# A change to a kernel

A Trainium2 kernel in raw Bass. Each change is traced through the code before it is run; then its result is given, and at the end why.

## The inputs

From the reference program:

~~~python
D_MODEL = 2048
BATCH = 1
SEQ = 256
DEPTH = 2
CHUNK = 64
Q_BLOCK = 128
NORM_EPS = 1e-6
A_HEADS = 8
A_HEAD_DIM = 128
IDX_HEADS = 16
IDX_DIM = 64
TOPK_MAX = 256
POOL_WINDOWS = (2, 4, 8, 16)
POOL_GROUP = 256
POOL_WIDTH = POOL_GROUP * len(POOL_WINDOWS)
C_HEADS = 8
Q_LORA = 512
KV_LORA = 256
QK_NOPE = 128
QK_ROPE = 64
V_HEAD = 128
ROPE_THETA = 10000.0
LRU_WIDTH = 1024
LRU_BLOCKS = 8
LRU_CONV = 4
LRU_C = 8.0
D_FF = 4096
FFN_CONV = 3
A_WIDTH = A_HEADS * A_HEAD_DIM
AB_IN = 3 * A_WIDTH + IDX_HEADS * IDX_DIM + IDX_DIM + IDX_HEADS + POOL_WIDTH
AB_OUT = A_WIDTH + POOL_WIDTH
CD_IN = Q_LORA + KV_LORA + QK_ROPE + 2 * LRU_WIDTH
CD_OUT = C_HEADS * V_HEAD + LRU_WIDTH
N_EVEN = (DEPTH + 1) // 2
N_ODD = DEPTH // 2
D_MIX = D_MODEL
N_GROUPS = 4
GROUP_W = D_MIX // N_GROUPS
HEAD_DIM = 128
N_HEADS = GROUP_W // HEAD_DIM
DIFF_QK_DIM = HEAD_DIM // 2
MOBA_BLOCK = 256
MOBA_TOPK = 3
MOBA_Q_CHUNK = 64
GLA_DK = HEAD_DIM // 2
GLA_DV = HEAD_DIM
GLA_RANK = 16
def setup_inputs(seed=0):
    out = dict(first_inputs(seed))
    for name, value in second_inputs(seed + 1).items():
        if name != "x":
            out[name + "_2"] = value
    return out
def setup_inputs(seed=0):
    import zlib
    import numpy as np
    out = dict(_drawn_inputs(seed))
    spreads = {}
    factors = {'q_norm_g': 4.454,
     'kv_norm_g': 3.309,
     'lru_ba': 5.176,
     'norm_g_2': 4.965,
     'fox_fb_2': 64.0,
     'diff_lam_2': 8.0,
     'diff_norm_g_2': 8.0,
     'gla_ba_2': 7.293,
     'gla_norm_g_2': 8.0,
     'final_norm_g_2': 7.681}
    for name, (base, spread) in spreads.items():
        noise = np.random.default_rng([zlib.crc32(name.encode()), seed]).standard_normal(out[name].shape)
        drawn = base * np.exp(spread * noise) if base else spread * noise
        out[name] = jnp.asarray(drawn.astype(out[name].dtype))
    for name, factor in factors.items():
        out[name] = (out[name] * factor).astype(out[name].dtype)
    return out
~~~

## The kernel

This version passes the check below. Parts that the changes do not touch are left out, as marked.

~~~python
import concourse.bass as bass
from concourse import mybir
from contextlib import ExitStack
import numpy as np
P = 128
T = 256
KT = 16
D_MODEL = KT * P
UB = 8
RAW = 4
SPLIT = 4
BANKS = 4
FF_T = 32
EPS = 1e-6
# ... lines 15 to 25 left out
    at, out = 0, {}
    for name, width in parts:
# ... lines 28 to 31 left out
VO, TO = offsets(VEC), offsets(TAB)
AB_QI, AB_MISC, AB_Q, AB_K, AB_U, AB_V, AB_WI = 0, 8, 9, 17, 25, 33, 33
AB_POOL, AB_SEL, AB_ACC, AB_KI = 42, 58, 60, 62
# ... lines 35 to 38 left out
Z_MISC, Z_GQ, Z_GK, Z_FQ, Z_FK, Z_DQ, Z_DK, Z_MQ, Z_MK, Z_G, Z_V = 0, 1, 3, 5, 9, 13, 17, 21, 25, 29, 45
# ... lines 40 to 42 left out
        self.first_norm = first_norm
        self.run = run
        self.index = index
        self.windows = windows
        self.pool = pool
        self.attend = attend
        self.attended = attended
        self.post_norm = post_norm
        self.mixer_cd = mixer_cd
        self.queries = queries
        self.lru = lru
        self.first_heads = first_heads
        self.last_heads = last_heads
        self.hybrid = hybrid
        self.last_gate = last_gate
        self.finish = finish
def program(nc, xT, pos, w, vec, tab, out, n_units):
# ... lines 60 to 62 left out
    with ctx:
        def sb(name, shape, dt=f32):
            return ctx.enter_context(nc.sbuf_tensor(name, shape, dt))
        with nc.sbuf_tensor("BIGR", [P, 64, T], f32r) as BIGR:
            pass
        BIG = sb("BIG", [P, 64, T])
        X = sb("X", [P, KT, T])
        H = sb("H", [P, 2, KT, T], f32r)
        HHI, HLO = H[:, 0], H[:, 1]
        with nc.sbuf_tensor("MR", [P, KT, T], f32r) as MR:
            pass
        M = sb("M", [P, KT, T])
# ... lines 75 to 77 left out
        V = sb("V", [P, VO["all"]])
        TB = sb("TB", [P, TO["all"]])
        TM = sb("TM", [P, 12, T])
        SMALL = sb("SMALL", [P, 64])
        RS = sb("RS", [P, T])
        BANK = [ctx.enter_context(nc.psum_tensor(f"BANK{b}", [P, 512], f32)) for b in range(8)]
        sems = {}
        def sem(name):
            if name not in sems:
                sems[name] = ctx.enter_context(nc.semaphore(name))
            return sems[name]
        def vcol(name, c):
            return V[:, bass.ds(c + VO[name], 1)]
        def tcol(name, n, at=0):
            return TB[:, TO[name] + at:TO[name] + at + n]
        ident, ones = tcol("ident", P), tcol("ones", P)
        def step_no(counts, name, n=1):
            counts[name] = counts.get(name, 0) + n
            return counts[name]
        class Run:
            def __init__(self, n, blocks, form, src, kind, dst=0, last=False, wide=False):
# ... lines 99 to 104 stand in the diff
        RUN_V = Run(8, KT, "q", "H", "q", AB_V)
        RUN_POOLED, RUN_HEADS = Run(16, UB, "f", "POOLED", "part"), Run(16, UB, "f", "HEADS", "m")
# ... lines 107 to 190 left out
        def head_small(what, h, at, n=1):
            return small(SM + 12 * (h % 2) + {"negmax": 0, "sums": 4, "recips": 8}[what] + at, n)
        def turned_flat(h):
# ... lines 194 to 200 stand in the diff
            def __init__(self, n, blocks, form, hi, lo):
                self.n, self.blocks, self.form, self.hi, self.lo = n, blocks, form, hi, lo
            def ends_unit(self, m):
                return (self.last(m) + 1) * self.blocks % UB == 0
            def last(self, m):
                return m | 1 if self.form == "v" else m
        def short_wait(eng, c, r, u0, m):
            if r.ends_unit(m):
                eng.wait_ge(sem("unit_used"), u0 + (r.last(m) + 1) * r.blocks // UB)
            else:
                eng.wait_ge(sem("short_out"), step_no(c, "short_out"))
# ... lines 212 to 216 left out
        FIRST_HEADS, LAST_HEADS = (Short(16, 4, "f", lambda m, k, at=at: HHI[:, at + k, :],
# ... lines 218 to 225 left out
        GROUPS = ("gla", "fox", "diff", "moba")
        GROUP_OUT = {"gla": Z_GQ, "fox": Z_FQ, "diff": Z_DQ, "moba": Z_MQ}
# ... lines 228 to 255 left out
        def tick(c):
            if c.get("side"):
                next(c["side"], None)
# ... lines 259 to 269 left out
        DIAG, DIAG_NEW = M[:, 12, :], M[:, 13, :]
        def blocks(tile2, odd, B):
            return tile2.rearrange("p i (m e r) -> p i m e r", e=2, r=B)[:, :, :, odd, :]
        def groups(eng, c, r, step, beside=None, led=0):
            if beside or r.n < BANKS or r.form == "q" or c.get("side"):
                beside = beside or iter(())
                for m in range(led, r.n):
                    step(m // BANKS, m % BANKS)
                    next(beside, None)
# ... lines 279 to 285 stand in the diff
            if full > first:
                with eng.Fori(first, full) as i:
                    for j in range(BANKS):
# ... lines 289 to 294 stand in the diff
            return [BANK[(o0 + 2 * (quad % 2) + t) % BANKS] for t in (0, 1)]
        def whole(parts):
# ... lines 297 to 306 left out
        def _(sp):
            for u in range(RAW):
                sp.dma_start(RING[u][:, :], w[u]).then_inc(sem(f"loaded{u}"), 16)
            with sp.Fori(1, n_units // RAW) as i:
                for s in range(RAW):
                    sp.wait_ge(sem("lo_done"), i * RAW + s - (RAW - 1))
                    sp.dma_start(RING[s][:, :], w[i * RAW + s]).then_inc(sem(f"loaded{s}"), 16)
            for u in range(n_units // RAW * RAW, n_units):
# ... lines 315 to 324 stand in the diff
            mm = nc.tensor.matmul
            def product(bank, s, kk, hi, lo, start, stop):
# ... lines 327 to 358 left out
            def lead(r, u0, o0):
                banks = lead_banks(o0)
                pe.wait_ge(sem("bank_free"), o0)
                for h in range(UB):
# ... lines 363 to 365 left out
                    for kk, o in order:
# ... lines 367 to 372 left out
                        else:
                            last = product(banks[o], (u0 + h) % SPLIT, block, HHI[:, k, :], HLO[:, k, :], *ends)
                        if k == KT - 1 and o < BANKS - 1:
# ... lines 376 to 400 stand in the diff
                u0, o0 = begin(c, r.units, r.n)
                led = BANKS if c.get("lead") else 0
                upo = r.blocks // UB
# ... lines 404 to 408 left out
                if r.src == "HID":
                    hid = step_no(c, "hid", FF_T) - FF_T
# ... lines 411 to 417 stand in the diff
                            step_v(i, j)
                        return
# ... lines 420 to 422 left out
                    for h in range(upo):
                        at = u0 + j * upo + h
                        pe.wait_ge(sem("lo_done"), i * (BANKS * upo) + (at + 1))
                        for kk in range(UB):
# ... lines 427 to 442 left out
                            else:
                                last = product(BANK[(o0 + j) % BANKS], at % SPLIT, kk, *src(k), *ends)
# ... lines 445 to 452 stand in the diff
                        pe.wait_ge(sem("bank_free"), o - (BANKS - 1))
                    for h in range(2 * upo):
                        at = u0 + (j - 1) * upo + h
                        pe.wait_ge(sem("lo_done"), i * (BANKS * upo) + (at + 1))
                        for kk in range(0, UB, 2):
                            k = (h * UB + kk) // 2
                            last = product_v([BANK[(o0 + j - 1 + t) % BANKS] for t in (0, 1)], at % SPLIT, kk, *src(k),
                                             k == 0, k == r.blocks - 1)
# ... lines 461 to 467 stand in the diff
                    pe.wait_ge(sem("bank_free"), o0 + m - (BANKS - 1))
                    if r.form == "v":
                        b0 = (m - 1) * r.blocks
                        if b0 % UB == 0:
                            pe.wait_ge(sem("lo_done"), u0 + b0 // UB + 1)
                        for k in range(r.blocks):
                            last = product_v([BANK[(o0 + m - 1 + t) % BANKS] for t in (0, 1)], (u0 + b0 // UB) % SPLIT,
                                             b0 % UB + 2 * k, r.hi(m, k), r.lo(m, k), k == 0, k == r.blocks - 1)
                    else:
                        for k in range(r.blocks):
                            b = m * r.blocks + k
                            if b % UB == 0:
                                pe.wait_ge(sem("lo_done"), u0 + b // UB + 1)
                            if ready and m == 0:
                                ready(k)
                            last = product(BANK[(o0 + m) % BANKS], (u0 + b // UB) % SPLIT, b % UB,
                                           r.hi(m, k), r.lo(m, k), k == 0, k == r.blocks - 1)
                    if r.ends_unit(m):
                        last.then_inc(sem("unit_used"), 1)
# ... lines 487 to 501 stand in the diff
                for n in range(32):
                    t, h = divmod(n, 16)
# ... lines 504 to 524 left out
                        mm(BANK[7][:, 0:T], ones, TM[:, k, :], start=k == 0, stop=k == n - 1).then_inc(sem("summed"), 1)
# ... lines 526 to 685 left out
            schedule(Engine(
# ... lines 687 to 690 left out
                last_heads=lambda: short(LAST_HEADS, head_ready(4)),
                hybrid=hybrid, last_gate=lambda l: drain_side(c), finish=sums))
        @block.scalar
        def _(act):
            c = {}
            A = nc.scalar.activation
            def high(at, i, per):
                if isinstance(i, int) and i * per + at >= n_units:
                    return
                act.wait_ge(sem(f"loaded{at % RAW}"), i * (per * 16 // RAW) + 16 * (at // RAW + 1))
                if least(i) * per + at >= SPLIT:
# ... lines 702 to 711 stand in the diff
                for quarter in range(4):
                    act.dma_start(X[:, 4 * quarter:4 * quarter + 4, :], xT[:, 4 * quarter:4 * quarter + 4, :])\
                       .then_inc(sem(f"x_in{quarter}"), 16)
# ... lines 715 to 752 stand in the diff
            def run(r, beside=None, l=0):
                u0, o0 = begin(c, r.units, r.n)
# ... lines 755 to 761 stand in the diff
                led = BANKS if c.get("lead") else 0
# ... lines 763 to 775 stand in the diff
                        A(M[:, i * BANKS + j, :], bank[:, 0:T], ACT.Copy).then_inc(sem("bank_free"), 1)
                    elif r.kind == "v" and j % 2:
# ... lines 778 to 786 left out
                    elif r.kind in ("m", "add"):
                        if not isinstance(i, int) or i:
                            act.wait_ge(sem("sq_added"), i * BANKS + (15 * e + j - 3))
                        act.wait_ge(sem("bank_free"), i * BANKS + (o0 + j + 1))
                        k = i * BANKS + j
                        A(TM[:, j, :], (M if r.kind == "m" else X)[:, k, :], ACT.Square).then_inc(sem("sq_done"), 1)
                        if r.kind == "add" and r.last:
                            A(M[:, k, :], X[:, k, :], ACT.Identity, scale=vcol("final", k)).then_inc(sem("gained"), 1)
                        elif r.kind == "add":
# ... lines 796 to 803 stand in the diff
                    if r.wide:
                        act.wait_ge(sem("y_scaled"), i * BANKS + (2 * p0 + j + 1))
                    else:
                        act.wait_ge(sem("bank_free"), i * BANKS + (o0 + j + 1))
                    if j % 2 == 0 and least(i) * 2 + p0 + j // 2 >= 2:
                        act.wait_ge(sem("gated"), i * 2 + (p0 + j // 2 - 1))
                    A(TM[:, j, :], TM[:, 8 + j, :], ACT.Identity, scale=vcol("ffn_w", i * BANKS + (192 * r.dst + 128 + j)),
                      bias=vcol("ffn_b", i * BANKS + (64 * r.dst + j))).then_inc(sem("tap"), 1)
                def gelu(i, j):
                    pair = i * 2 + (p0 + j // 2)
                    act.wait_ge(sem("conv"), i * (2 * BANKS) + 2 * (2 * p0 + j + 1))
# ... lines 815 to 840 stand in the diff
                    t = n // 16
# ... lines 842 to 850 left out
                def leave(m, bank):
                    act.wait_ge(sem("bank_free"), o0 + m + 1)
                    A(BIGR[:, AB_U + m, :], M[:, 8 + m, :], ACT.Copy).then_inc(sem("pool_hi"), 1)
# ... lines 854 to 875 left out
                        act.wait_ge(sem("normed"), step_no(c, "normed"))
# ... lines 877 to 893 left out
                def leave(m, bank):
                    if m < 8:
                        A(big(CD_GR + m), bank[:, 0:T], ACT.Sigmoid, bias=vcol("lru_ba", m)).then_inc(sem("bank_free"), 1)
                        return
                    if m >= 12:
                        act.wait_ge(sem("lru_in"), m - 11)
                    A(TM[:, m % 4, :], bank[:, 0:T], ACT.Sigmoid, bias=vcol("lru_bx", m - 8)).then_inc(sem("bank_free"), 1)
# ... lines 901 to 925 left out
            def hi(n, N, done):
                act.wait_ge(sem("lru_out"), done)
                A(BIGR[:, CD_A + n:CD_A + N, :], BIG[:, CD_GR + n:CD_GR + N, :], ACT.Copy).then_inc(sem("lru_hi"), 1)
            def mixer_cd():
                o0 = c["output"]
                y0 = o0 + RUN_C.n + RUN_X.n + Q_RUN.n + KN_RUN.n + KV_RUN.n + LRU_RUN.n
                free = c["unit"] + sum(r.units for r in (RUN_C, RUN_X, RUN_Y)) + 12
# ... lines 933 to 943 stand in the diff
                act.wait_ge(sem("forget_exp"), 2 * l + 1)
# ... lines 945 to 1035 left out
        def _(dve):
# ... lines 1037 to 1039 left out
            def then(ins):
                ins.then_inc(sem("dve_step"), 1)
                dve.wait_ge(sem("dve_step"), step_no(c, "dve_step"))
            def low(at, i, per):
                if isinstance(i, int) and i * per + at >= n_units:
                    return
                dve.wait_ge(sem("hi_done"), i * per + (at + 1))
                TT(WLO[at % SPLIT][:, :, :], RING[at % RAW][:, :].rearrange("p (k n) -> p k n", k=UB),
                   WHI[at % SPLIT][:, :, :].bitcast(f32), ALU.subtract).then_inc(sem("lo_done"), 1)
            def both(dst, bank):
                return v.tensor_reduce(dst, bank[:, :].rearrange("p (a t) -> p t a", a=2), AX.X, ALU.add)
            def halve(k, name, l):
                dve.wait_ge(sem("normed_hi"), c.get("hi", 0) + k + 1)
# ... lines 1053 to 1076 stand in the diff
                c["summed"] += n
# ... lines 1078 to 1100 stand in the diff
                scale()
                for j in range(BANKS):
                    if j < BANKS - 1:
                        dve.wait_ge(sem("lead_out"), step_no(c, "lead_out"))
# ... lines 1105 to 1109 left out
            def run(r, beside=None, l=0):
# ... lines 1111 to 1136 left out
                def taps(i, j):
                    z, y, wc = TM[:, j, :], TM[:, 8 + j, :], lambda k: vcol("ffn_w", i * BANKS + (192 * r.dst + 64 * k + j))
                    dve.wait_ge(sem("tap"), i * BANKS + (f0 + j + 1))
                    STT(z[:, 1:T], y[:, 0:T - 1], wc(1), z[:, 1:T], ALU.mult, ALU.add).then_inc(sem("conv"), 1)
                    dve.wait_ge(sem("conv"), i * (2 * BANKS) + (2 * (f0 + j) + 1))
# ... lines 1142 to 1152 stand in the diff
                        dve.wait_ge(sem("unit_used"), i * per + (u0 + (j + 1) * upo))
                    if r.src == "HEADS":
                        m = M[:, i * BANKS + j, :]
                        TT(m, m, bank[:, 0:T], ALU.add).then_inc(sem("bank_free"), 1)
                    if r.src == "HID":
                        both(M[:, i * BANKS + j, :], bank).then_inc(sem("bank_free"), 1)
                    if r.kind == "add":
                        x = X[:, i * BANKS + j, :]
                        if r.wide:
                            TT(x, x, bank[:, 0:T], ALU.add).then_inc(sem("half_added"), 1)
                            dve.wait_ge(sem("half_added"), i * BANKS + (a0 + j + 1))
                            TT(x, x, bank[:, T:2 * T], ALU.add).then_inc(sem("bank_free"), 1)
                        else:
                            TT(x, x, bank[:, 0:T], ALU.add).then_inc(sem("bank_free"), 1)
                    if r.kind in ("f", "ffn"):
# ... lines 1168 to 1175 stand in the diff
                        ALU.mult, ALU.subtract).then_inc(sem("normed_lo"), 1)
                led = BANKS if c.get("lead") else 0
# ... lines 1178 to 1189 stand in the diff
            def short(r, leave=None):
                u0, o0 = begin(c, r.n * r.blocks // UB, r.n)
                for m in range(r.n):
                    if leave:
                        short_wait(dve, c, r, u0, m)
# ... lines 1195 to 1208 stand in the diff
                v.memset(BIG[64:128, AB_KI, :], 0.0)
                v.memset(BIG[0:64, AB_KI + 1, :], 0.0)
# ... lines 1211 to 1213 left out
                for n in range(32):
                    t, h = divmod(n, 16)
                    W = P * (t + 1)
                    wi = tokens(AB_WI, 2)[:, t, h:h + 1]
# ... lines 1218 to 1244 left out
                def leave(m, bank):
                    TS(M[:, 8 + m, :], bank[:, 0:T], vcol("pool_b", m), vcol("pool_scale", m), ALU.add, ALU.mult)\
                        .then_inc(sem("bank_free"), 1)
                    dve.wait_ge(sem("bank_free"), o0 + m + 1)
                    if m:
                        half(m - 1)
# ... lines 1251 to 1307 left out
                                .then_inc(sem("normed"), 1)
# ... lines 1309 to 1337 left out
                def leave(m, bank):
                    if m >= 8:
                        dve.wait_ge(sem("bank_free"), o0 + m + 1)
                        TT(M[:, m - 8, :], M[:, m - 8, :], TM[:, m % 4, :], ALU.mult).then_inc(sem("lru_in"), 1)
# ... lines 1342 to 1415 left out
                v.tensor_tensor_scan(e, TB[rows, TO["ones"]:TO["ones"] + T], x, 0.0, ALU.mult, ALU.add)\
# ... lines 1417 to 1469 left out
                    last = v.tensor_tensor_scan(CUM[:, i, :], tcol("ones", T), TM[:, 4 + i, :], 0.0, ALU.mult, ALU.add)
# ... lines 1471 to 1599 left out
            def hybrid(l):
# ... lines 1601 to 1606 left out
            def last_gate(l):
                drain_side(c)
                whole(gate("moba", l))
# ... lines 1610 to 1618 stand in the diff
                run=run, index=index, windows=lambda: None, pool=pool, attend=attend, attended=lambda: drain_side(c),
                post_norm=post_norm, mixer_cd=mixer_cd, queries=queries, lru=lru,
                first_heads=lambda: short(FIRST_HEADS, add_partial), last_heads=lambda: short(LAST_HEADS, add_partial),
                hybrid=hybrid, last_gate=last_gate, finish=finish))
        @block.gpsimd
        def _(pool):
            c = {}
            g = nc.gpsimd
            def then(ins):
                ins.then_inc(sem("pool_step"), 1)
                pool.wait_ge(sem("pool_step"), step_no(c, "pool_step"))
            def run(r, beside=None, l=0):
# ... lines 1631 to 1634 left out
                if r.kind == "ffn":
                    p0 = c.get("pairs", 0)
                    c["pairs"] = p0 + r.n // 2
                    def step(i, j):
# ... lines 1639 to 1641 left out
                        done = i * 2 + (p0 + k + 1)
# ... lines 1643 to 1645 left out
                        pool.wait_ge(sem("gated"), done)
                        g.tensor_copy(BIGR[:, i * 2 + k, :], a).then_inc(sem("hid_hi"), 1)
                        pool.wait_ge(sem("hid_hi"), done)
                        g.tensor_tensor(BIGR[:, i * 2 + (FF_T + k), :], a, BIGR[:, i * 2 + k, :].bitcast(f32), ALU.subtract)\
# ... lines 1650 to 1665 stand in the diff
                    src = u
# ... lines 1667 to 1672 left out
                    mean = M[:, 4:6, :]
# ... lines 1674 to 1683 left out
            def hybrid(l):
# ... lines 1685 to 1690 left out
                g.memset(M[64:128, 8:12, :], 0.0)
# ... lines 1692 to 1708 stand in the diff
    K, N = a.shape
    b = a.reshape(K // P, P, N // P, P).transpose(2, 0, 1, 3).reshape(-1, UB, P, P)
    return b.transpose(0, 2, 1, 3).reshape(-1, P, UB * P)
def stream_pairs(a):
    K, N = a.shape
    return a.reshape(K // P, P, N // (2 * P), 2, P).transpose(2, 0, 3, 1, 4).reshape(-1, UB, P, P)\
        .transpose(0, 2, 1, 3).reshape(-1, P, UB * P)
def stream_quads(a):
    K, N = a.shape
    return a.reshape(K // P, P, N // (4 * P), 4, P).transpose(2, 0, 3, 1, 4).reshape(-1, UB, P, P)\
        .transpose(0, 2, 1, 3).reshape(-1, P, UB * P)
def stream_led(a):
    return np.concatenate([stream_quads(a[:, :4 * P]), stream(a[:, 4 * P:])])
def turn(half, dim):
    r = np.zeros((P, P), np.float32)
    for at in range(0, P, dim):
# ... lines 1725 to 1732 left out
    for at in range(0, P, dim):
# ... lines 1734 to 1754 left out
    rows = np.zeros((P, 4, P), np.float32)
# ... lines 1756 to 1758 left out
    return np.concatenate([np.asarray(t[n], np.float32) for n, _ in TAB], 1)
def parameters(i):
    def rows(a, at=0):
# ... lines 1762 to 1777 left out
    return np.concatenate([v[n] for n, _ in VEC], 1)
def weights(i):
    parts = []
    pad = lambda a, n: np.concatenate([a, np.zeros((a.shape[0], n - a.shape[1]), a.dtype)], 1)
    q, k, v, qi, ki, wi, u = np.split(i["ab_w_in"][0], np.cumsum([1024, 1024, 1024, 1024, 64, 16]), 1)
    parts += [stream(a) for a in (qi, np.concatenate([ki, ki], 1))] + [stream_pairs(pad(wi, 2 * P))]
    parts += [stream(a) for a in (u, q, k)]
    parts += [np.concatenate([a.reshape(2, P, 2, P).transpose(2, 0, 1, 3).reshape(4, P, P) for a in i["pool_w"][0]])
              .reshape(2, UB, P, P).transpose(0, 2, 1, 3).reshape(2, P, UB * P), stream_quads(v)]
    def ffn(l):
# ... lines 1788 to 1823 left out
~~~

## The check

Each version is built for the chip and then run in the instruction-level simulator with its race detector on. The run must end, and the outputs must be finite and agree with the reference within bounds. A version can fail by a data race, a semaphore race, a deadlock, NaN or inf, wrong values, a read of memory that it has not written, or a refusal by the build. The simulator fills memory that was never written with NaN and refuses most reads of bytes that still belong to an earlier tile. The race detector takes semaphore waits and drains, with what follows from them, as order. Queue order serves between TensorE's matmuls and transposes, except in the row-tile case below; on another engine it does not order a compute instruction's write after an earlier compute instruction's read, whatever the distance. It also counts as data races, when nothing orders them, two engines on one PSUM bank and 32-partition quadrant, reads included; two matmuls from different row tiles of one tiling mode into one bank and quadrant; and two Pool instructions in which different Q7 cores both read or both write the same 16 partitions, the cores being counted from each operand's start partition. A wait on an engine's compute instruction covers its earlier compute instructions. Most reads of SBUF or PSUM bytes last written under another tensor's name are refused, padding included.

## Change 1, to the kernel above

~~~diff
--- before.py
+++ after.py
@@ -99,6 +99,7 @@
                 self.n, self.blocks, self.form, self.src, self.wide = n, blocks, form, src, wide
                 self.kind, self.dst, self.last = kind, dst, last
                 self.units = n * blocks // UB
+                self.tail = last or kind == "m"
         FFN = {l: [Run(64, KT, "f", "H", "ffn", l), Run(16, FF_T, "f", "HID", "m", wide=True)] for l in (0, 1)}
         RUNS_INDEX = [Run(9, KT, "f", "H", "f", AB_QI), Run(2, KT, "v", "H", "v", AB_WI)]
         RUN_U, RUN_QK = Run(8, KT, "f", "H", "f", AB_U), Run(16, KT, "f", "H", "f", AB_Q)
@@ -194,7 +195,7 @@
             return TM[:, 4 + 2 * (h % 2):6 + 2 * (h % 2), :].rearrange("p a b -> p (a b)")[:, 0:3 * P]
         def head_bank(h):
             return BANK[7][:, 0:T]
-        RS_COL, NEG_LAM, LAM_E, TOP8, LRU_C, FOX_F, SM = 0, 12, 14, 16, 24, 32, 40
+        RS_COL, ROOT_1, NEG_LAM, LAM_E, TOP8, LRU_C, FOX_F, SM = 0, 8, 12, 14, 16, 24, 32, 40
         def small(at, n=1):
             return SMALL[:, at:at + n]
         class Short:
@@ -279,7 +280,7 @@
                 for _ in beside:
                     pass
                 return
-            full = r.n // BANKS - (1 if r.last else 0)
+            full = r.n // BANKS - (1 if r.tail else 0)
             first = 2 if led else 1
             for m in range(led, first * BANKS):
                 step(m // BANKS, m % BANKS)
@@ -289,6 +290,9 @@
                         step(i, j)
             for m in range(full * BANKS, r.n):
                 step(m // BANKS, m % BANKS)
+        SUMMED_ADDED = (1, 3, 5, 7, 9, 10)
+        FIRST_UNITS = ((0,), (1, 2), (3,)) + ((),) * 5
+        FINAL = ((0, 4), (4, 4), (8, 4), (12, 2), (14, 2))
         def lead_banks(o0):
             return [BANK[4], BANK[5], BANK[6], BANK[(o0 + 3) % BANKS]]
         def quad_banks(o0, quad):
@@ -315,10 +319,10 @@
                 sp.wait_ge(sem("lo_done"), u - (RAW - 1))
                 sp.dma_start(RING[u % RAW][:, :], w[u]).then_inc(sem(f"loaded{u % RAW}"), 16)
             sp.wait_ge(sem("lo_done"), n_units)
-            for n, (name, k) in enumerate((("final", 0), ("final", 4), ("final_pool", 12), ("final", 8))):
-                sp.wait_ge(sem(name), 1 if name == "final_pool" else k // 4 + 1)
-                sp.dma_start(out[:, k:k + 4, :], M[:, k:k + 4, :]).then_inc(sem("stored"), 16)
-            sp.wait_ge(sem("stored"), 64)
+            for part, (k, n) in enumerate(FINAL):
+                sp.wait_ge(sem("final"), part + 1)
+                sp.dma_start(out[:, k:k + n, :], M[:, k:k + n, :]).then_inc(sem("stored"), 16)
+            sp.wait_ge(sem("stored"), 16 * len(FINAL))
         @block.tensor
         def _(pe):
             c = {}
@@ -376,25 +380,29 @@
                             last.then_inc(sem("lead_out"), 1)
                     last.then_inc(sem("unit_used"), 1)
                     tick(c)
+                    if h:
+                        square_sums((2 * h - 2, 2 * h - 1))
+                square_sums((KT - 2, KT - 1))
                 c["normed"] = None
-            def sums(columns=False):
-                n = step_no(c, "event")
-                if n == 1:
-                    pe.wait_ge(sem("tables"), 32)
-                pe.wait_ge(sem("sq_added"), 15 * n)
+            def square_sums(tiles):
+                if tiles[0] == 0:
+                    step_no(c, "event")
+                    pe.wait_ge(sem("tables"), 16)
+                for k in tiles:
+                    pe.wait_ge(sem("sq_done"), 16 * c["event"] - 15 + k)
+                    last = mm(BANK[7][:, 0:T], ones, TM[:, k % 4, :], start=k == 0, stop=k == KT - 1)
+                    last.then_inc(sem("sq_read" if k < KT - 1 else "summed"), 1)
+            def sums():
+                pe.wait_ge(sem("sq_added"), 15 * step_no(c, "added"))
                 mm(BANK[7][:, 0:T], ones, TM[:, 4, :], start=True, stop=False)
-                pe.wait_ge(sem("sq_done"), 16 * n)
-                last = mm(BANK[7][:, 0:T], ones, TM[:, 3, :], start=False, stop=True)
-                if columns:
-                    for t in (0, 1):
-                        for at in (4, 3):
-                            last = mm(BANK[7][:, T + t:T + t + 1], TM[:, at, t * P:(t + 1) * P], ones[:, 0:1],
-                                      start=at == 4, stop=at == 3)
-                last.then_inc(sem("summed"), 1)
-            def scale():
-                if c.get("scale"):
-                    sums(c["scale"] == "columns")
-                    c["scale"] = None
+                pe.wait_ge(sem("sq_done"), 16 * step_no(c, "event"))
+                mm(BANK[7][:, 0:T], ones, TM[:, 3, :], start=False, stop=True).then_inc(sem("summed"), 1)
+            def columns():
+                c["columns"] = False
+                pe.wait_ge(sem("rs_done"), step_no(c, "rs_done"))
+                for t in (0, 1):
+                    last = mm(BANK[7][:, T + t:T + t + 1], RS[0:1, t * P:(t + 1) * P], ones[0:1, 0:1], start=True, stop=True)
+                last.then_inc(sem("rs_turned"), 1)
             def run(r, beside=None, l=0):
                 if r.form == "q":
                     return run_q(r)
@@ -411,7 +419,6 @@
                 if led:
                     c["lead"] = False
                     lead(r, u0, o0)
-                    scale()
                 def step(i, j):
                     if r.form == "v":
                         if j % 2:
@@ -445,8 +452,12 @@
                         last.then_inc(sem("unit_used"), 1)
                         tick(c)
                     if isinstance(i, int) and i == 0 and j == 0:
-                        scale()
+                        if c.get("scale"):
+                            sums()
+                            c["scale"] = False
                         c["normed"] = None
+                    if c.get("columns") and i * BANKS + j == led + 1:
+                        columns()
                 def step_v(i, j):
                     o = i * BANKS + (o0 + j)
                     if not isinstance(i, int) or o >= BANKS:
@@ -461,7 +472,8 @@
                         last.then_inc(sem("unit_used"), 1)
                 groups(pe, c, r, step, beside and beside(l, o0), led)
                 if r.src == "MIXED":
-                    new_tiles("final" if r.last else "columns")
+                    new_tiles()
+                    c["scale"], c["columns"] = not r.last, not r.last
             def short(r, ready=None):
                 u0, o0 = begin(c, r.n * r.blocks // UB, r.n)
                 for m in range(1, r.n, 2) if r.form == "v" else range(r.n):
@@ -487,15 +499,16 @@
                         tick(c)
                     else:
                         last.then_inc(sem("short_out"), 2 if r.form == "v" else 1)
-            def new_tiles(scaling):
-                c["normed"], c["scale"] = c.get("norm_tiles", 0), scaling
+            def new_tiles():
+                c["normed"] = c.get("norm_tiles", 0)
                 c["norm_tiles"] = c["normed"] + KT
             def first_norm():
-                new_tiles("columns")
+                new_tiles()
+                c["lead"], c["columns"] = True, True
             def post_norm(name, l, pre, pl):
                 sums()
-                new_tiles("columns" if pre == "norm2" else "rows")
-                c["lead"] = True
+                new_tiles()
+                c["lead"], c["columns"] = True, pre == "norm2"
             def index(l, o0):
                 yield
                 pe.wait_ge(sem("bank_free"), o0)
@@ -702,10 +715,12 @@
                     act.wait_ge(sem("unit_used"), i * per + (at - (SPLIT - 1)))
                 A(WHI[at % SPLIT][:, :, :], RING[at % RAW][:, :].rearrange("p (k n) -> p k n", k=UB), ACT.Copy)\
                     .then_inc(sem("hi_done"), 1)
-            def square(k, x, event):
+            def square(k, x, taken, n):
                 if k >= 4:
-                    act.wait_ge(sem("sq_added"), 15 * event + (k - 3))
+                    act.wait_ge(sem(taken), 15 * n + (k - 3))
                 A(TM[:, k % 4, :], x, ACT.Square).then_inc(sem("sq_done"), 1)
+            def table_of_roots():
+                A(small(ROOT_1), ones[:, 0:1], ACT.Sqrt)
             def halve(k, name, l):
                 A(HHI[:, k, :], X[:, k, :], ACT.Identity, scale=vcol(name, KT * l + k)).then_inc(sem("normed_hi"), 1)
             def first_norm():
@@ -715,38 +730,39 @@
                     if quarter == 0:
                         act.dma_start(V[:, 0:KT], vec[:, 0:KT]).then_inc(sem("gains"), 16)
                 act.dma_start(TB[:, :], tab).then_inc(sem("tables"), 16)
-                act.dma_start(V[:, KT:], vec[:, KT:]).then_inc(sem("tables"), 16)
-                for quarter in range(4):
-                    high(quarter, 0, 0)
-                    act.wait_ge(sem(f"x_in{quarter}"), 16)
-                    if quarter == 0:
-                        act.wait_ge(sem("gains"), 16)
-                    for k in range(4 * quarter, 4 * quarter + 4):
-                        halve(k, "mix_pre", 0)
-                        square(k, X[:, k, :], 0)
-                c["event"], c["scale"] = 1, "columns"
-            def root(at, columns=False):
+                act.dma_start(V[:, KT:], vec[:, KT:]).then_inc(sem("vectors"), 16)
+                c["lead"], c["scale"] = ("mix_pre", 0), True
+            def root(at):
                 act.wait_ge(sem("mean_sq"), step_no(c, "rstd"))
-                if columns:
-                    A(small(RS_COL + 2, 2), small(RS_COL, 2), ACT.Sqrt)
                 A(TM[:, 11, :], at, ACT.Sqrt).then_inc(sem("root"), 1)
             def scale():
                 if c.get("scale"):
-                    root(RS[:, :], c["scale"] == "columns")
+                    root(RS[:, :])
                     c["scale"] = None
             def lead(r, u0):
-                (name, l), e, x0 = c["lead"], step_no(c, "event") - 1, step_no(c, "x_new", KT) - KT
+                (name, l), e = c["lead"], step_no(c, "lead_event") - 1
+                x0 = step_no(c, "x_new", KT) - KT if u0 else 0
                 for p in range(UB):
+                    for at in FIRST_UNITS[p] if u0 == 0 else ():
+                        high(at, 0, 0)
                     for k in (2 * p, 2 * p + 1):
-                        act.wait_ge(sem("x_new"), x0 + k + 1)
+                        if u0:
+                            act.wait_ge(sem("x_new"), x0 + k + 1)
+                        elif k % 4 == 0:
+                            act.wait_ge(sem(f"x_in{k // 4}"), 16)
+                            if k == 0:
+                                act.wait_ge(sem("gains"), 16)
                         halve(k, name, l)
                     for k in (2 * p, 2 * p + 1):
-                        square(k, X[:, k, :], e)
+                        square(k, X[:, k, :], "sq_read", e)
                     if p >= 2:
                         high(u0 + SPLIT + p - 2, 0, 0)
                         tick(c)
                 high(u0 + SPLIT + 6, 0, 0)
                 tick(c)
+                if u0 == 0:
+                    act.wait_ge(sem("tables"), 16)
+                    act.wait_ge(sem("vectors"), 16)
                 scale()
                 high(u0 + SPLIT + 7, 0, 0)
                 tick(c)
@@ -755,7 +771,9 @@
                 upo = r.blocks // UB
                 per = BANKS * upo
                 if r.kind in ("m", "add"):
-                    e = step_no(c, "event") - 1
+                    e = step_no(c, "added") - 1
+                    if r.kind == "m" or r.last:
+                        table_of_roots()
                 if r.kind == "ffn":
                     p0 = c.get("pairs", 0)
                     c["pairs"] = p0 + r.n // 2
@@ -763,13 +781,22 @@
                 if led:
                     lead(r, u0)
                     c["lead"] = None
+                if r.kind in ("v", "q") and r is not RUN_V:
+                    act.wait_ge(sem("rs_columns"), step_no(c, "rs_columns"))
                 def step(i, j):
                     bank = BANK[(o0 + j) % BANKS]
-                    for h in range(upo - 1):
+                    taps_led = led and r.kind == "ffn" and isinstance(i, int) and (i, j) == (1, 0)
+                    early = upo if r.kind in ("m", "add") or taps_led else upo - 1
+                    for h in range(early):
                         high(u0 + SPLIT + j * upo + h, i, per)
                         tick(c)
                     if isinstance(i, int) and i == 0 and j == 0:
                         scale()
+                    if taps_led:
+                        for m in range(BANKS):
+                            tap(0, m)
+                            if m % 2:
+                                gelu(0, m)
                     if r.kind == "part" or r.kind == "v" and j % 2 or r.kind == "q" and j == 3:
                         act.wait_ge(sem("unit_used"), i * per + (u0 + (j + 1) * upo))
                     if r.kind == "part":
@@ -796,8 +823,9 @@
                             halve(k, "norm2", 1)
                     if r.kind == "ffn":
                         tap(i, j)
-                    high(u0 + SPLIT + j * upo + upo - 1, i, per)
-                    tick(c)
+                    for h in range(early, upo):
+                        high(u0 + SPLIT + j * upo + h, i, per)
+                        tick(c)
                     if r.kind == "ffn" and j % 2:
                         gelu(i, j)
                 def tap(i, j):
@@ -815,26 +843,27 @@
                     if least(i) * 2 + p0 + j // 2 >= 2:
                         act.wait_ge(sem("gated"), pair - 1)
                     A(TM[:, 4 + j // 2, :], TM[:, j - 1, :], ACT.Gelu_apprx_tanh).then_inc(sem("gelu_done"), 1)
-                if led and r.kind == "ffn":
-                    for j in range(BANKS):
-                        tap(0, j)
-                        if j % 2:
-                            gelu(0, j)
                 groups(act, c, r, step, beside and beside(l, o0), led)
                 if r.kind == "add":
-                    c["scale"] = "final" if r.last else "columns"
-            def short(r, leave=None):
+                    c["scale"] = True
+            def short(r, leave=None, early=False):
                 u0, o0 = begin(c, r.n * r.blocks // UB, r.n)
                 for m in range(r.n):
-                    short_wait(act, c, r, u0, m)
-                    if leave:
+                    if leave and not early:
+                        short_wait(act, c, r, u0, m)
                         leave(m, BANK[(o0 + m) % BANKS])
+                    elif not early:
+                        short_wait(act, c, r, u0, m)
+                    elif not r.ends_unit(m):
+                        step_no(c, "short_out")
                     if m == r.last(m) and r.ends_unit(m):
                         high(u0 + SPLIT + ((m + 1) * r.blocks // UB - 1), 0, 0)
                         tick(c)
+                    if early:
+                        leave(m, BANK[(o0 + m) % BANKS])
             def post_norm(name, l, pre, pl):
                 root(TM[:, 10, :])
-                c["lead"], c["scale"] = (pre, pl), "columns" if pre == "norm2" else "rows"
+                c["lead"], c["scale"] = (pre, pl), True
             def index(l, o0):
                 yield
                 for n in range(32):
@@ -933,11 +962,12 @@
                 c["side"] = together(later(7, constants()), later(10, mla_norm(o0)), later(23, conv()), later(42, states()),
                                      later(51, lru_out(y0)), later(58, heads("mla", 0, free)))
             def last_heads():
-                e, o0 = step_no(c, "event") - 1, c["output"]
+                e, o0 = step_no(c, "added") - 1, c["output"]
+                table_of_roots()
                 def leave(m, bank):
                     act.wait_ge(sem("bank_free"), o0 + m + 1)
-                    square(m, M[:, m, :], e)
-                short(LAST_HEADS, leave)
+                    square(m, M[:, m, :], "sq_added", e)
+                short(LAST_HEADS, leave, early=True)
             def log_gates(l):
                 act.wait_ge(sem("forget_abs"), l + 1)
                 A(TM[32:36, 1, :], TM[32:36, 1, :], ACT.Exp, scale=-1.0).then_inc(sem("forget_exp"), 1)
@@ -1053,24 +1083,12 @@
                 STT(HLO[:, k, :], X[:, k, :], vcol(name, KT * l + k), HHI[:, k, :].bitcast(f32), ALU.mult, ALU.subtract)\
                     .then_inc(sem("normed_lo"), 1)
             def first_norm():
-                for quarter in range(4):
-                    low(quarter, 0, 0)
-                    dve.wait_ge(sem(f"x_in{quarter}"), 16)
-                    if quarter == 0:
-                        dve.wait_ge(sem("gains"), 16)
-                    for k in range(4 * quarter, 4 * quarter + 4):
-                        halve(k, "mix_pre", 0)
-                c["hi"], c["scale"] = KT, "columns"
-                dve.wait_ge(sem("tables"), 32)
-            def mean(width, to, columns=False):
+                c["lead"], c["scale"], c["columns"] = (None, ("mix_pre", 0)), True, True
+            def mean(width, to):
                 dve.wait_ge(sem("summed"), c["summed"])
-                if columns:
-                    TS(small(RS_COL, 2), BANK[7][:, T:T + 2], 1.0 / width, EPS, ALU.mult, ALU.add)
                 TS(to, BANK[7][:, 0:T], 1.0 / width, EPS, ALU.mult, ALU.add).then_inc(sem("mean_sq"), 1)
-            def reciprocal(to, columns=False):
+            def reciprocal(to):
                 dve.wait_ge(sem("root"), step_no(c, "rstd"))
-                if columns:
-                    v.reciprocal(small(RS_COL, 2), small(RS_COL + 2, 2))
                 then(v.reciprocal(to, TM[:, 11, :]))
             c["summed"] = 0
             def squares(n):
@@ -1078,23 +1096,38 @@
             def scale():
                 if c.get("scale"):
                     squares(1)
-                    mean(D_MODEL, RS[:, :], c["scale"] == "columns")
-                    reciprocal(RS[:, :], c["scale"] == "columns")
+                    mean(D_MODEL, RS[:, :])
+                    dve.wait_ge(sem("root"), step_no(c, "rstd"))
+                    v.reciprocal(RS[:, :], TM[:, 11, :]).then_inc(sem("rs_done"), 1)
+                    dve.wait_ge(sem("rs_done"), step_no(c, "rs_done"))
                     c["scale"] = None
+            def columns():
+                c["columns"] = False
+                dve.wait_ge(sem("rs_turned"), step_no(c, "rs_turned"))
+                v.tensor_copy(small(RS_COL, 2), BANK[7][:, T:T + 2]).then_inc(sem("rs_columns"), 1)
             def lead(r, u0, o0, leave):
-                (post, l), (pre, pl) = c["lead"]
+                post, (pre, pl) = c["lead"]
                 for p in range(UB):
+                    for at in FIRST_UNITS[p] if u0 == 0 else ():
+                        low(at, 0, 0)
                     for k in (2 * p, 2 * p + 1):
-                        then(STT(TM[:, 8 + k % 2, :], M[:, k, :], vcol(post, KT * l + k), TM[:, 10, :], ALU.mult, ALU.mult))
-                        TT(X[:, k, :], X[:, k, :], TM[:, 8 + k % 2, :], ALU.add).then_inc(sem("x_new"), 1)
-                        if k:
-                            halve(k - 1, pre, pl)
+                        if post:
+                            then(STT(TM[:, 8 + k % 2, :], M[:, k, :], vcol(post[0], KT * post[1] + k), TM[:, 10, :],
+                                     ALU.mult, ALU.mult))
+                            TT(X[:, k, :], X[:, k, :], TM[:, 8 + k % 2, :], ALU.add).then_inc(sem("x_new"), 1)
+                            if k:
+                                halve(k - 1, pre, pl)
+                        else:
+                            halve(k, pre, pl)
+                    if p == 2 and c.get("owed"):
+                        low(c["owed"], 0, 0)
+                        c["owed"] = None
                     if p >= 3:
-                        if p == UB - 1:
+                        if post and p == UB - 1:
                             halve(KT - 1, pre, pl)
                         low(u0 + SPLIT + p - 3, 0, 0)
                         tick(c)
-                c["hi"] += KT
+                c["hi"] = c.get("hi", 0) + KT
                 for h in (5, 6):
                     low(u0 + SPLIT + h, 0, 0)
                     tick(c)
@@ -1142,11 +1175,18 @@
                     STT(z[:, 2:T], y[:, 0:T - 2], wc(0), z[:, 2:T], ALU.mult, ALU.add).then_inc(sem("conv"), 1)
                 def step(i, j):
                     bank = BANK[(o0 + j) % BANKS]
-                    for h in range(upo - 1):
+                    taps_led = led and r.kind == "ffn" and isinstance(i, int) and (i, j) == (1, 0)
+                    early = upo if taps_led else upo - 1
+                    for h in range(early):
                         low(u0 + SPLIT + j * upo + h, i, per)
                         tick(c)
                     if isinstance(i, int) and i == 0 and j == 0:
                         scale()
+                    if c.get("columns") and i * BANKS + j == led + 2:
+                        columns()
+                    if taps_led:
+                        for m in range(BANKS):
+                            taps(0, m)
                     if r.kind == "add" and not r.last and not (isinstance(i, int) and i == 0 and j == 0):
                         low_of(i * BANKS + (j - 1), i * BANKS + j)
                     if r.kind in ("f", "add", "ffn", "m"):
@@ -1168,8 +1208,12 @@
                         scaled(i, j, bank)
                     if r.kind == "ffn":
                         taps(i, j)
-                    low(u0 + SPLIT + j * upo + upo - 1, i, per)
-                    tick(c)
+                    if r.kind == "m" and isinstance(i, int) and i * BANKS + j == r.n - 1:
+                        c["owed"] = u0 + SPLIT + r.units - 1
+                        return
+                    for h in range(early, upo):
+                        low(u0 + SPLIT + j * upo + h, i, per)
+                        tick(c)
                 def low_of(k, n):
                     dve.wait_ge(sem("normed_hi"), n + c["hi"])
                     STT(HLO[:, k, :], X[:, k, :], vcol("norm2", k + KT), HHI[:, k, :].bitcast(f32),
@@ -1178,12 +1222,9 @@
                 if led:
                     lead(r, u0, o0, scaled)
                     c["lead"] = None
-                    if r.kind == "ffn":
-                        for j in range(BANKS):
-                            taps(0, j)
                 groups(dve, c, r, step, beside and beside(l, o0), led)
                 if r.kind == "add":
-                    c["scale"] = "final" if r.last else "columns"
+                    c["scale"], c["columns"] = True, not r.last
                     if not r.last:
                         low_of(KT - 1, KT)
                         c["hi"] += KT
@@ -1195,14 +1236,16 @@
                         leave(m, BANK[(o0 + m) % BANKS])
                     elif not r.ends_unit(m):
                         step_no(c, "short_out")
-                    if m == r.last(m) and r.ends_unit(m):
+                    if r is LAST_HEADS and m == r.n - 1:
+                        c["owed"] = u0 + SPLIT + (r.n * r.blocks // UB - 1)
+                    elif m == r.last(m) and r.ends_unit(m):
                         low(u0 + SPLIT + ((m + 1) * r.blocks // UB - 1), 0, 0)
                         tick(c)
             def post_norm(name, l, pre, pl):
                 squares(1)
                 mean(D_MODEL, TM[:, 10, :])
                 reciprocal(TM[:, 10, :])
-                c["lead"], c["scale"] = ((name, l), (pre, pl)), "columns" if pre == "norm2" else "rows"
+                c["lead"], c["scale"], c["columns"] = ((name, l), (pre, pl)), True, pre == "norm2"
             def index(l, o0):
                 dve.wait_ge(sem("bank_free"), o0)
                 k = BIG[:, AB_MISC, :]
@@ -1610,9 +1653,8 @@
             def finish():
                 scale()
                 dve.wait_ge(sem("gained"), KT)
-                v.tensor_copy(TM[:, 4, :], RS[:, :]).then_inc(sem("rs_copied"), 1)
-                for k in (0, 4, 8):
-                    TT(M[:, k:k + 4, :], M[:, k:k + 4, :], RS[:, :].rearrange("p (a t) -> p a t", a=1).broadcast_to([P, 4, T]),
+                for k, n in FINAL:
+                    TT(M[:, k:k + n, :], M[:, k:k + n, :], RS[:, :].rearrange("p (a t) -> p a t", a=1).broadcast_to([P, n, T]),
                        ALU.mult).then_inc(sem("final"), 1)
             schedule(Engine(
                 first_norm=first_norm,
@@ -1650,16 +1692,17 @@
                             .then_inc(sem("hid_lo"), 1)
                     groups(pool, c, r, step)
             def sums():
-                n = step_no(c, "event") - 1
+                n = step_no(c, "added") - 1
+                done = 16 * SUMMED_ADDED[n]
                 for k in range(15):
-                    pool.wait_ge(sem("sq_done"), 16 * n + k + 1)
+                    pool.wait_ge(sem("sq_done"), done + k + 1)
                     if k == 0:
                         g.tensor_copy(TM[:, 4, :], TM[:, 0, :]).then_inc(sem("sq_added"), 1)
                     else:
                         pool.wait_ge(sem("sq_added"), 15 * n + k)
                         g.tensor_tensor(TM[:, 4, :], TM[:, 4, :], TM[:, k % 4, :], ALU.add).then_inc(sem("sq_added"), 1)
             def windows():
-                pool.wait_ge(sem("tables"), 32)
+                pool.wait_ge(sem("tables"), 16)
                 pool.wait_ge(sem("bank_free"), RUNS_INDEX[0].n + RUNS_INDEX[1].n + RUN_U.n)
                 for gr in range(4):
                     u = BIG[:, AB_U + 2 * gr:AB_U + 2 * gr + 2, :]
@@ -1692,17 +1735,11 @@
                 g.memset(M[0:64, 12:16, :], 0.0)
                 g.tensor_copy(M[0:64, 8:12, :], k[0:64])
                 g.tensor_copy(M[64:128, 12:16, :], k[64:128]).then_inc(sem("keys_halved"), 1)
-            def finish():
-                pool.wait_ge(sem("gained"), KT)
-                pool.wait_ge(sem("rs_copied"), 1)
-                for k in range(12, 16):
-                    last = g.tensor_tensor(M[:, k, :], M[:, k, :], TM[:, 4, :], ALU.mult)
-                last.then_inc(sem("final_pool"), 1)
             nothing = lambda *a, **k: None
             schedule(Engine(
-                first_norm=sums, run=run, index=nothing, windows=windows, pool=nothing, attend=nothing, attended=nothing,
-                post_norm=lambda *a: sums(), mixer_cd=nothing, queries=nothing, lru=nothing, first_heads=nothing,
-                last_heads=sums, hybrid=hybrid, last_gate=nothing, finish=finish))
+                first_norm=nothing, run=run, index=nothing, windows=windows, pool=nothing, attend=nothing, attended=nothing,
+                post_norm=nothing, mixer_cd=nothing, queries=nothing, lru=nothing, first_heads=nothing,
+                last_heads=sums, hybrid=hybrid, last_gate=nothing, finish=nothing))
 def columns(a):
     return np.ascontiguousarray(a.reshape(-1, P).T)
 def stream(a):
~~~

### Trace

1. Hunks in order.
- `Run.tail`: "m" runs peel their last group. `ROOT_1` is SMALL column 8. `groups` uses `tail`.
- `SUMMED_ADDED`, `FIRST_UNITS` and `FINAL` are added. The SP store loop takes five parts.
- PE: `square_sums` inside `lead` (BANK[7], TM[0:4], `sq_done`, `sq_read`, `summed`); `sums` shortened; `columns` added (RS row 0, BANK[7] columns T and T+1); `first_norm` sets `lead`.
- ACT: `square` takes its semaphore name; `table_of_roots`; `vectors` split from `tables`; `lead` also serves u0 = 0; a `rs_columns` wait; early weight splits; the FFN taps move to step (1,0).
- DVE: `first_norm` becomes a lead with no post norm; `rs_done`; `columns`; an owed low unit; `finish` does all of M.
- Pool: `sums` is called for added events only, at offsets from `SUMMED_ADDED`; the `tables` wait is 16; `finish` is removed.
- The host packing (`stream`, `stream_led`, `weights`) has no hunk.

2. Loop bounds. For a 16-output "m" run, `full` = 4-1 = 3, so steps 12 to 15 are unrolled. DVE's last-step test `i * BANKS + j == r.n - 1` then meets a Python integer. For the now-led first run, r.n = 9, full = 2 and first = 2: steps 4 to 7, no Fori, then step 8. Every output is covered once.

3. Can the first lead start? ACT at p=0 splits unit 0, halves tiles 0 and 1 after `x_in0` and `gains`, and squares both. DVE does `low(0)` and its two halves. PE can take h=0. At p=1 units 1 and 2 are split, at p=2 unit 3. `high(4)` at p=2 needs `unit_used` 1, which h=0 gives. DVE reaches `low(4)` at p=3. No cycle.

4. Squares ring. For k=4, ACT waits `sq_read` >= 1. PE gives that in `square_sums((0,1))` after h=1, which needs tiles 2 and 3. On a later lead DVE lags one tile, so tile 3 is halved at p=2 while k=4 is handled. That halve needs only `normed_hi` for tile 3, issued by ACT at p=1. At k=15 the wait is 12 and PE has given up to 12 after h=6. Each lead gives 15 `sq_read` and one `summed`, so `15*e` with e from `lead_event` matches. Closed.

5. Event offsets. PE waits `16*event - 15 + k`: for event 1, k=0 that is 1, and for k=15 it is 16. The added events stand at 1, 3, 5, 7, 9 and 10 if leads alternate with "m" sums and the final two adds have no lead between them. Pool waits 17 for the first, after the 16 squares of event 0. The whole schedule is left out, but nothing printed disagrees.

6. Tables and vectors. Does DVE read V[:, KT:] too early, since its wait of 32 is gone? Its first halves use `mix_pre`, l=0, which is V[:, 0:16], covered by `gains` through `normed_hi`. ACT waits `tables` and `vectors` before `scale()`, and DVE's scale waits on `root`, so its later reads follow. PE waits `tables` 16 before reading `ones`. Pool's `windows` also waits for bank counts, which come after DVE's scale. Closed.

7. Columns. On the first run led = 4, so PE calls `columns` at step 5, after `rs_done`. DVE gives `rs_done` after reading BANK[7] for the mean, so the two engines do not meet in that bank. The product is a [1,128] stationary row by a [1,1] one: out [128,1], the reciprocal root turned. DVE copies at step 6 after `rs_turned`. A `start=True` on column T+1 clears the bits of column T but not its data, as the Trainium skill's PSUM page says. ACT's `rs_columns` count over the later runs rests partly on lines left out.

8. `table_of_roots` writes SMALL column 8, between the RS columns and `NEG_LAM` at 12. Its input `ones` is loaded by then. No printed reader takes column 8.

9. Owed low. After an "m" run of U units from u0, the owed unit is u0+SPLIT+U-1, which is the next run's u0+3. The next lead does it at p=2, before h=3 needs it and before `low(u0+4)` at p=3. ACT has already split its high half. `lo_done` order is kept.

10. Final stores. `FINAL` covers 4+4+4+2+2 = 16 tiles. Five `final` increments meet waits 1 to 5, and `stored` reaches 80. Complete.

11. What weights does the new first lead multiply? PE's lead takes one unit per h, and the square sums for tiles 2h-2 and 2h-1 follow each later h. That pace is eight units, two k blocks and four outputs per unit. `lead_banks` names four banks, and `lead_out` is raised at `k == KT - 1 and o < BANKS - 1`. `stream_quads` packs exactly this: transpose (2,0,3,1,4) puts k0 of outputs 0 to 3, then k1 of outputs 0 to 3, in unit 0. `stream_led` uses it for the first 512 columns of a led run.

12. The first led run is now `RUNS_INDEX[0]`, whose weights begin `w`. `weights` still has `stream(a) for a in (qi, np.concatenate([ki, ki], 1))`. `stream` puts output 0 with k=0..7 in unit 0, output 0 with k=8..15 in unit 1, output 1 in units 2 and 3, and so on. At h=0 the lead therefore multiplies tiles 0 and 1 by eight blocks that all belong to output 0, and sends them to four banks. The last unit holds output 3, k=8..15, and is applied to k=14 and 15 for outputs 0 to 3.

13. Could the omitted lines choosing `order` and `block` repair this by reading the plain layout? At h=0 only tiles 0 and 1 are certain to be ready. Unit 1 holds k=8..15, while ACT's square of tile 4 waits on `sq_read`, given only after h=1. Consuming the plain layout would need tile 15 by h=1 and would lock against that wait. The working pace is the quad layout, so the mismatch stays.

14. Effect. Index query tiles AB_QI to AB_QI+3, eight of the 16 index heads, become finite but wrong mixtures. Units 8 onward still hold outputs 4 to 8 and are right. The index scores and the key selection change with them. How many keys the selection drops is in lines left out; the kernel keeps `AB_SEL` and `TOP8` for it, so selection appears to matter.

15. Weighing. The printed semaphore counts, ring order and bank accesses close. The weight layout of the newly led first run does not match, on every schedule and without any error. The `rs_columns` count is a lesser, unseen risk. The forecast is an ordinary end with finite, wrong outputs.

Verdict before the run: it gives wrong values (chance of passing: 7 in 100).

### Result

The version failed with a data race.

~~~text
RaceCondition: Single-core race (core 0)
READ(RS) without proper synchronization with prior op WRITE(RS) which is DVE instruction #2273, but this READ is only synchronized with DVE instructions through #2270.
Prior Instruction I-23360 : DVE Reciprocal wait:S[root]>=12 out=[dt.float32@RS_set:[[256, 128], [1, 256]]] in=[dt.float32@TM_set+2816:[[3072, 128], [1, 256]]]  update:S[rs_done]++1
Current Instruction I-12337 :  PE Matmult wait:S[rs_done]>=3 out=[dt.float32@BANK7_set+256:[[512, 128], [1, 1]]] in=[dt.float32@TB_set+128:[[3073, 1], [1, 1]], dt.float32@RS_set:[[256, 1], [1, 128]]] start_tensor_calc=True stop_tensor_calc=True tile_size=(32, 128) tile_position=(0, 0) 
~~~

## Trying a fix

PE's `columns` reads RS after `rs_done` >= 3, while the prior DVE Reciprocal writes RS and also raises `rs_done`. DVE's `scale` raises it at every scaling, but PE's `step_no(c, "rs_done")` advances only in `columns`, which row-only post-norms skip. The third read therefore waits for 3; likely schedule positions make its own scaling the sixth. The new line in PE's `columns` sets this off. PE must count all scalings. `new_tiles` matches them one for one: `first_norm`, each `post_norm`, each "MIXED" run. The second read has the same short count, hidden by a led run's `lo_done` waits. Separately, the packing mismatch of steps 11 and 12 would surface afterwards: `stream(qi)` feeds a lead that needs `stream_led`.

~~~diff
--- before.py
+++ after.py
@@ -400,5 +400,5 @@
             def columns():
                 c["columns"] = False
-                pe.wait_ge(sem("rs_done"), step_no(c, "rs_done"))
+                pe.wait_ge(sem("rs_done"), c["rs_done"])
                 for t in (0, 1):
                     last = mm(BANK[7][:, T + t:T + t + 1], RS[0:1, t * P:(t + 1) * P], ones[0:1, 0:1], start=True, stop=True)
@@ -501,4 +501,5 @@
                         last.then_inc(sem("short_out"), 2 if r.form == "v" else 1)
             def new_tiles():
+                step_no(c, "rs_done")
                 c["normed"] = c.get("norm_tiles", 0)
                 c["norm_tiles"] = c["normed"] + KT
@@ -1818,5 +1819,5 @@
     pad = lambda a, n: np.concatenate([a, np.zeros((a.shape[0], n - a.shape[1]), a.dtype)], 1)
     q, k, v, qi, ki, wi, u = np.split(i["ab_w_in"][0], np.cumsum([1024, 1024, 1024, 1024, 64, 16]), 1)
-    parts += [stream(a) for a in (qi, np.concatenate([ki, ki], 1))] + [stream_pairs(pad(wi, 2 * P))]
+    parts += [stream_led(qi), stream(np.concatenate([ki, ki], 1)), stream_pairs(pad(wi, 2 * P))]
     parts += [stream(a) for a in (u, q, k)]
     parts += [np.concatenate([a.reshape(2, P, 2, P).transpose(2, 0, 1, 3).reshape(4, P, P) for a in i["pool_w"][0]])
~~~

Each `columns` read now waits for the reciprocal of its own scaling, and DVE can raise that count before it reaches its `rs_turned` wait, so no cycle forms. `stream_led(qi)` keeps sixteen units and gives the first lead its quad order; the tail stays plain. The main risks are a left-out scaling that bypasses `new_tiles`, and a race in the last layer or final stores that the early stop hid. Both look smaller than the evidence for the repair. Chance of passing: 80 in 100.

The patched version passed the check.

The run confirms the two counting hunks and the packing hunk together, not each alone; the patched version was not run on a chip. The patch cures the race: each `columns` read waits for its own scaling. No part of the change is given up, and that wait is needed. Counting where PE's `lead` and `step` form the sums would serve too. That the third read belongs to the sixth scaling, and that the second read is led and so hidden by `lo_done`, rests on left-out lines.

## Why change 1 failed

The rule comes from the code: a wait on a cumulative semaphore must count every increment ordered before the one it needs, since an older one can satisfy it. Before the change PE never read RS. `sums(columns=True)` formed the column sums from TM[:, 4] and TM[:, 3], under waits on `sq_added` and `sq_done`, so no such count was needed.

A led run hides the lag. At step 5 the `lo_done` target is `u0 + 12`, and DVE reaches that count after RS. With `led` 0, `columns()` comes at step 1, where the `lo_done` target is `u0 + 4` and the `bank_free` target `o0 - 2`, both before the new scaling.

The second fault has its own rule: the host must pack a run in the order in which its loop reads it, and a lead reads quads.

On a chip, the race does harm. The Trainium skill's overview says that engines synchronize only through semaphores, so PE can read the old RS. It can also write BANK[7] while DVE reads it for the mean, a collision by the skill's PSUM page.

The trace in hindsight. Step 7 is right that on the first run "PE calls `columns` at step 5, after `rs_done`", since both counts are 1 there. It went wrong in closing with "so the two engines do not meet in that bank" without tracing a later call: at the third, the wait does not reach the scaling in hand, so neither RS nor BANK[7] is ordered by it. It looked for an unseen risk in `rs_columns`, which is incremented once per `columns()`. The printed contrast was enough: in `post_norm` DVE sets scaling to `True` always and columns only for `pre == "norm2"`, and the `rs_done` increment in `scale()` does not depend on columns. Step 15's "The printed semaphore counts, ring order and bank accesses close" is false for the same reason.

Steps 11 to 13 named a second fault, and the code bears it out. The patched version does not have it, since it packs `qi` with `stream_led`. That the layout alone fails the comparison was not run: the race ended the run before any output was compared.

To carry over. When a wait on a cumulative semaphore stands in a conditional branch, count the producer's increments on the paths that skip it, and trace a later call as well as the first. Check separately a call made where another wait, here `lo_done` in a led run, no longer hides the lag.
